# A change to a kernel

A Trainium2 kernel in raw Bass for eight cores. Each change is traced through the code before it is run; then its result is given, and at the end why.

## The inputs

From the reference program:

~~~python
D_MODEL = 1024
BATCH = 16
SEQ = 2048
DEPTH = 2
N_EVEN = (DEPTH + 1) // 2
N_ODD = DEPTH // 2
MIX_HALF = D_MODEL // 2
HGRN_HEADS = 4
HGRN_DK = 128
HGRN_DV = MIX_HALF // HGRN_HEADS
HGRN_CHUNK = 64
HGRN_K = HGRN_HEADS * HGRN_DK
HGRN_V = HGRN_HEADS * HGRN_DV
SGU_GROUPS = 4
SGU_CH = MIX_HALF // SGU_GROUPS
SGU_CHUNK = 128
CONV_CH = MIX_HALF
CONV_WIDTH = 31
MLA_HEADS = 4
MLA_NOPE = 128
MLA_ROPE = 64
MLA_V = 128
MLA_Q_RANK = 384
MLA_KV_RANK = 256
ATTN_BLOCK = 128
ROPE_THETA = 10000.0
D_FF = -(-8 * D_MODEL // (3 * 256)) * 256
EPS = 1e-6
IN_EVEN = 2 * HGRN_K + 2 * HGRN_V + 2 * MIX_HALF
IN_ODD = 2 * CONV_CH + MLA_Q_RANK + MLA_KV_RANK + MLA_ROPE
F32 = jnp.float32
def setup_inputs(seed: int = 0) -> dict:
    key = jax.random.key(seed)
    ks = iter(jax.random.split(key, 32))
    def dense(shape, fan_in):
        return jax.random.normal(next(ks), shape, F32) * fan_in ** -0.5
    def gain(shape):
        return 1.0 + 0.02 * jax.random.normal(next(ks), shape, F32)
    def bias(shape):
        return 0.02 * jax.random.normal(next(ks), shape, F32)
    x = jax.random.normal(next(ks), (BATCH, SEQ, D_MODEL), F32)
    offsets = jax.random.randint(next(ks), (BATCH, 1), 0, 4096, dtype=jnp.int32)
    positions = offsets + jnp.arange(SEQ, dtype=jnp.int32)[None, :]
    return {
        "x": x,
        "positions": positions,
        "mix_norm": gain((DEPTH, D_MODEL)),
        "ffn_norm": gain((DEPTH, D_MODEL)),
        "ffn_gate": dense((DEPTH, D_MODEL, D_FF), D_MODEL),
        "ffn_up": dense((DEPTH, D_MODEL, D_FF), D_MODEL),
        "ffn_down": dense((DEPTH, D_FF, D_MODEL), D_FF),
        "w_in_even": dense((N_EVEN, D_MODEL, IN_EVEN), D_MODEL),
        "w_out_even": dense((N_EVEN, D_MODEL, D_MODEL), D_MODEL),
        "hgrn_lb_logits": jax.random.normal(next(ks), (N_EVEN + 1, HGRN_K), F32),
        "hgrn_gnorm": gain((N_EVEN, HGRN_V)),
        "sgu_ln_g": gain((N_EVEN, MIX_HALF)),
        "sgu_ln_b": bias((N_EVEN, MIX_HALF)),
        "sgu_w": 0.5 * dense((N_EVEN, SGU_GROUPS, SGU_CHUNK, SGU_CHUNK), SGU_CHUNK),
        "sgu_b": gain((N_EVEN, SGU_GROUPS, SGU_CHUNK)),
        "w_in_odd": dense((N_ODD, D_MODEL, IN_ODD), D_MODEL),
        "w_out_odd": dense((N_ODD, D_MODEL, D_MODEL), D_MODEL),
        "conv_w": dense((N_ODD, CONV_WIDTH, CONV_CH), CONV_WIDTH),
        "conv_b": bias((N_ODD, CONV_CH)),
        "conv_ln_g": gain((N_ODD, CONV_CH)),
        "conv_ln_b": bias((N_ODD, CONV_CH)),
        "mla_q_norm": gain((N_ODD, MLA_Q_RANK)),
        "mla_w_uq": dense((N_ODD, MLA_Q_RANK, MLA_HEADS * (MLA_NOPE + MLA_ROPE)), MLA_Q_RANK),
        "mla_kv_norm": gain((N_ODD, MLA_KV_RANK)),
        "mla_w_ukv": dense((N_ODD, MLA_KV_RANK, MLA_HEADS * (MLA_NOPE + MLA_V)), MLA_KV_RANK),
        "final_norm": gain((D_MODEL,)),
    }
~~~

## The kernel

This version passes the check below. Parts that the changes do not touch are left out, as marked.

~~~python
import numpy as np
from contextlib import ExitStack
import concourse.bass as bass
import concourse.mybir as mybir
from concourse.bass_utils import run_bass_kernel_spmd
F32 = mybir.dt.float32
BF16 = mybir.dt.bfloat16
I32 = mybir.dt.int32
AF = mybir.ActivationFunctionType
ALU = mybir.AluOpType
AX = mybir.AxisListType
NCORES = 8
SEQ = 2048
D = 1024
DFF = 2816
T = 512
NSUB = T // 128
NTILE = SEQ // T
NT = 2 * NTILE
NST = 2 * NT
NCH = DFF // 128
NG = 6
EPS = 1e-6
ATT_SCALE = 192.0 ** -0.5
NWF = 6
NWM = 6
NF = D // 128
NCV = 8
NEX = 5
WBLK = 2048
# ... lines 31 to 33 left out
    def add(name, n):
        nonlocal off
        lay[name] = (off, n)
        off += n
# ... lines 38 to 55 left out
COLS, NCOL = _col_layout()
def _fm(v, nchunk):
    return np.ascontiguousarray(np.asarray(v, np.float32).reshape(nchunk, 128).T)
def att_order(j):
    return list(range(j * NSUB, j * NSUB + NSUB)) + list(range(0, j * NSUB))
def down_steps(p):
    out = []
    for cb in range(2):
        for kg in range(NG):
            for f in range(4):
                piece = [("D", p, cb, kg, f)]
                if kg == NG - 1 and p < NT:
                    piece.append(("st", p, 4 * cb + f))
                elif p >= NT and cb == 1 and kg == 0:
                    piece.append(("nq", "o", p, f))
                out.append(piece)
    return out
def flat(pieces):
    return [st for piece in pieces for st in piece]
def final_steps(p):
    return ([("nq", "o", p, f) for f in range(4, NF)] + [("ns", "o", p)], [("nr", "o", p)], [("nh", "o", p, f) for f in range(NF)])
def attention_steps(s, pieces):
    order = [(h, kb) for h in range(4) for kb in att_order(s % NTILE)]
    n, last = len(order), att_order(s % NTILE)[-1]
    S = [("S", s) + o for o in order]
# ... lines 81 to 93 left out
def out_steps(s):
    out = []
    for f in range(NF):
        out.append(("y", s, f // 4, f % 4))
        if f:
            out.append(("nq", "F", s, f - 1))
    return out + [("nq", "F", s, NF - 1), ("ns", "F", s)]
def slot_steps(s):
    p = s - 1
    out = []
    up = [("F", p, ch) for ch in range(NCH)] if p >= 0 else []
    mixing, nxt = s < NST, s + 1 < NST
    def F(n):
        for _ in range(n):
            if up:
                out.append(up.pop(0))
    def nF(what, *fs):
        if p >= 0:
            out.extend((what, "F", p) + ((f,) if f is not None else ()) for f in fs or (None,))
    def nm(what, *fs):
        if nxt:
            out.extend((what, "m", s + 1) + ((f,) if f is not None else ()) for f in fs or (None,))
    def xm():
        if nxt:
            out.extend(("xm", s + 1, f) for f in range(NF))
    def add(name, *ks):
        out.extend((name, s, k) for k in ks)
    def y():
        if p >= 0:
            out.extend(out_steps(p))
    def mixed(pieces, every):
        new = [list(piece) for piece in pieces]
        for f in range(NF):
            new[every * (f + 1) - 1] += ([("nh", "m", s + 1, f)] if nxt else []) + [("xy", s, f)]
        return new
    down = down_steps(p) if p >= 0 else []
    if not mixing:
        y()
        nF("nr")
        nF("nh", *range(NF))
        F(NCH)
        return out + flat(down) + [st for part in final_steps(p) for st in part]
    if s == 0:
# ... lines 137 to 163 left out
    if s < NT:
# ... lines 165 to 204 left out
        nm("ns")
        F(NCH)
        nm("nr")
        out.extend(flat(mixed(down, 3)))
# ... lines 209 to 252 left out
    add("mv", 0)
    F(NCH)
    out.extend(attention_steps(s, mixed(down, 2)))
    if s == NST - 1:
        out.extend(st for part in final_steps(p) for st in part)
    return out
def psum_uses(step):
    what, s = step[0], step[1]
# ... lines 261 to 270 left out
    if what in ("Pf", "Pi", "Pg", "Pq", "Pv", "Pu", "po", "pn", "z", "kt"):
# ... lines 272 to 279 left out
    if what in ("cq", "ck", "kr", "kn", "vt"):
# ... lines 281 to 297 left out
def att_index(s, h, kb):
    order = att_order(s % NTILE)
    return h * len(order) + order.index(kb)
def mixer_blocks(s):
    if s < NT:
        ends = [("Pf", 1), ("Pf", 3), ("Pi", 3), ("Pi", 3), ("Pg", 1), ("Pg", 3), ("Pq", 1), ("Pq", 3),
                ("Pv", 3), ("Pv", 3), ("Pu", 1), ("Pu", 3)]
        sizes = [WBLK] * 16
    else:
        ends = [("a", 1), ("a", 1), ("a", 3), ("a", 3), ("cq", 1), ("ck", 0), ("kr", 0), ("qr", 3), ("qr", 3), ("vt", 3)]
        ends += [("cv", g) for g in range(NCV)]
        sizes = [WBLK] * 7 + [1536, 1536] + [WBLK] * (1 + NCV + 4)
    ends = ends + [("y", 0, 3), ("y", 0, 3), ("y", 1, 3), ("y", 1, 3)]
    return [(i, n, (s,) + e) for i, (n, e) in enumerate(zip(sizes, ends))]
def ffn_blocks(p):
    out = []
    for b in range(NCH // 2):
        out.append((2 * b, WBLK, (p, "g", 2 * b + 1)))
        out.append((2 * b + 1, WBLK, (p, "u", 2 * b + 1)))
    for cb in range(2):
        for kg in range(NG):
            out.append((NCH + cb * NG + kg, WBLK if kg < NG - 1 else WBLK // 2, (p, "d", cb, 3) if kg == NG - 1 else None))
    return out
NBF = NCH + 2 * NG
NBM0, NBM1 = 16, 14 + NCV
class Sig:
    def __init__(self, nc, es, name, n):
        self.sem = es.enter_context(nc.semaphore(name))
        self.n = n
    def at(self, t, k=0):
        return self.sem, t * self.n + k + 1
class Use:
    def __init__(self, n, tile, fsem, dsem):
        self.ps = tile
        self.fsem = fsem
        self.dsem = dsem
        self.free = (dsem, n)
        self.full = (fsem, n + 1)
        self.empty = (dsem, n + 1)
def build_program():
    nc = bass.Bass("TRN2", target_bir_lowering=False)
    def din(name, shape, dt=F32):
        return nc.dram_tensor(name, list(shape), dt, kind="ExternalInput").ap()
# ... lines 341 to 346 left out
    scanm_d = din("scan_mask", [1, T])
    wmix_d = [din("wmix0", [NBM0, 128, WBLK]), din("wmix1", [NBM1, 128, WBLK])]
    wffn_d = din("wffn", [2, NBF, 128, WBLK])
    out_d = nc.dram_tensor("out", [NT, NF, 128, T], F32, kind="ExternalOutput").ap()
    mid_d = nc.dram_tensor("mid", [NT, NF, 128, T], F32, kind="Internal").ap()
    xv = [x_d, mid_d]
    wmixb_d = [nc.dram_tensor("wmixb%d" % l, [n, 128, WBLK], BF16, kind="Internal").ap() for l, n in enumerate((NBM0, NBM1))]
    wffnb_d = nc.dram_tensor("wffnb", [2, NBF, 128, WBLK], BF16, kind="Internal").ap()
    es = ExitStack()
    with es:
        def sb(name, shape, dt):
            return es.enter_context(nc.sbuf_tensor("sb_" + name, list(shape), dt))
        def semaphore(name):
            return es.enter_context(nc.semaphore(name))
        def sig(name, n):
            return Sig(nc, es, name, n)
        psum = [es.enter_context(nc.psum_tensor("ps%d" % i, [128, 512], F32)) for i in range(8)]
        bank_full = [semaphore("bank%d_full" % i) for i in range(8)]
        bank_empty = [semaphore("bank%d_empty" % i) for i in range(8)]
        U = {}
        counts = [0] * 8
        ring = att_ring = 0
        starts = [("nr", "m", 0)]
        for step in starts + [st for s in range(NST + 1) for st in slot_steps(s)]:
            for key, bank in psum_uses(step):
                if bank is None:
                    bank = 4 + ring % 4
                    ring += 1
                elif bank == "att":
                    bank = (4, 5, 7)[att_ring % 3]
                    att_ring += 1
                U[key] = Use(counts[bank], psum[bank], bank_full[bank], bank_empty[bank])
                counts[bank] += 1
        cols = sb("cols", [128, NCOL], F32)
        def col(name, i=0, n=1):
            o, _ = COLS[name]
            return cols[:, o + i:o + i + n]
        consts = sb("consts", [128, 3, 128], BF16)
        ident = consts[:, 0, :]
        maskHG = consts[:, 1, :]
        maskAT = consts[:, 2, :]
        onesb = sb("onesb", [128, 128], BF16)
        ones2 = sb("ones2", [128, 128], BF16)
        onesd = sb("onesd", [128, 128], BF16)
        xr = sb("xr", [128, NF, T], F32)
        xn = sb("xn", [128, NF, T], F32)
        acc = sb("acc", [128, T], F32)
        sq = [sb("sq%d" % i, [128, T], F32) for i in range(2)]
        sum_hi, sum_lo = sq[0][:].bitcast(BF16)[:, 0:T], sq[0][:].bitcast(BF16)[:, T:2 * T]
        hTm = sb("hTm", [128, 8, T], BF16)
        hTF = sb("hTF", [128, 8, T], BF16)
        act_t = sb("act", [128, NCH, T], BF16)
        mixT = sb("mixT", [128, 8, T], BF16)
        gb = [sb("gb%d" % i, [128, T], BF16) for i in range(4)]
        wF = [sb("wF%d" % i, [128, WBLK], BF16) for i in range(NWF)]
        wM = [sb("wM%d" % i, [128, WBLK], BF16) for i in range(NWM)]
        lbc = sb("lbc", [128, 8], F32)[:]
        arena = sb("arena", [128, 35000], BF16)
        def views():
            at = 0
            def cut(shape, dt):
                nonlocal at
                n = 2 * int(np.prod(shape)) if dt != BF16 else int(np.prod(shape))
                v = arena[:, at:at + n]
                at += n
                assert at <= 35000, at
                if dt != BF16:
                    v = v.bitcast(dt)
                if len(shape) == 2:
                    v = v.rearrange("p (a b) -> p a b", b=shape[1])
                return v
            return cut
        cut = views()
        F1, F2, F3 = cut([4, T], F32), cut([4, T], F32), cut([4, T], F32)
        qP = cut([4, T], BF16)
        kP = cut([4, T], BF16)
        ug = kP
        kTM = cut([4, 512], BF16)
        vnb = kTM
        iTM = cut([4, 512], BF16)
        gg = cut([4, T], BF16)
        sbf_raw = cut([8 * 512], BF16)
        SBF = sbf_raw.rearrange("p (a b) -> p a b", b=512)
        zt = sbf_raw.bitcast(F32).rearrange("p (a b) -> p a b", b=512)
        Zb = [cut([512], F32) for _ in range(2)]
        Wt = cut([512], F32)
        scanm = cut([T], F32)
        sgubias = cut([512], F32)
        sguw = cut([4, 128], BF16)
        BMID, DG, GE = cut([4, 8], F32), cut([4, 8], F32), cut([4, 8], F32)
        E30 = cut([4], F32)
        sums, sumsq, mean, msq = cut([16], F32), cut([16], F32), cut([16], F32), cut([16], F32)
        rstd16, nmr = cut([16], F32), cut([16], F32)
        mhalf16 = cut([16], F32)
        act_raw = act_t[:].rearrange("p a b -> p (a b)")
        v0 = act_raw[:, 0:4096].bitcast(F32).rearrange("p (a b) -> p a b", b=512)
        ug0, vnb0 = act_t[:, 8:12, :], act_t[:, 12:16, :]
        zt0 = act_raw[:, 8192:10240].bitcast(F32).rearrange("p (a b) -> p a b", b=512)
        vsq0 = act_raw[:, 10240:11264].bitcast(F32)
        def gating(s):
            return (v0, ug0, vnb0, zt0) if s == 0 else (F3, ug, vnb, zt)
        def osq(h):
            return F2[:, h, 0:256].bitcast(BF16)
        cut = views()
        Kn = cut([4, SEQ], BF16)
        kr = cut([SEQ], BF16)
        Vc = cut([SEQ // 128, 512], BF16)
        HG = cut([NCV, 16 + T // 2], BF16)
        CSN = cut([T], F32)
        cq_raw = cut([5 * 512], BF16)
        cqb = cq_raw[:, 0:1536].rearrange("p (a b) -> p a b", b=512)
        ckb = cq_raw[:, 1536:2560].rearrange("p (a b) -> p a b", b=512)
        ex = [cq_raw[:, i * 512:(i + 1) * 512] for i in range(NEX)]
        Mq, Mk = cut([T], F32), cut([T], F32)
        rkv = cut([4], F32)
        qnT, qrT = cut([4, T], BF16), cut([4, T], BF16)
        rz = [cut([T], F32) for _ in range(2)]
        oc, orc = cut([T], F32), cut([T], F32)
        dacc = (CSN, Mq)
        den_hi, den_lo = Mk.bitcast(BF16)[:, 0:T], Mk.bitcast(BF16)[:, T:2 * T]
        cvF = hTm[:].rearrange("p a b -> p (a b)").bitcast(F32).rearrange("p (a b) -> p a b", b=T)
        wF_in = [semaphore("wF%d_loaded" % i) for i in range(NWF)]
        wM_in = [semaphore("wM%d_loaded" % i) for i in range(NWM)]
        xn_in = [semaphore("xn%d_loaded" % i) for i in range(NF)]
        stored = [semaphore("xr%d_stored" % i) for i in range(NF)]
        wF_kept = [semaphore("wF%d_kept" % i) for i in range(NWF)]
        wM_kept = [semaphore("wM%d_kept" % i) for i in range(NWM)]
        cols_in = semaphore("cols_loaded")
        scanm_in = semaphore("scan_mask_loaded")
        sgub_in = semaphore("sgu_bias_loaded")
        ident_in = semaphore("consts_loaded")
        sguw_in = semaphore("sgu_w_loaded")
        sguw_masked = semaphore("sgu_w_masked")
        pos_in = semaphore("pos_loaded")
        setup_dve = semaphore("setup_dve")
        setup_act = semaphore("setup_act")
        dve_step = semaphore("dve_step")
        act_step = semaphore("act_step")
        pool_step = semaphore("pool_step")
        squared = sig("norm_squared", NF)
        added = sig("norm_added", NF - 1)
        split = sig("norm_sum_split", 1)
        rstd_s = sig("norm_rstd", 1)
        normed = sig("norm_scaled", NF)
        wd_part = sig("down_block_used", 2 * (NG - 1))
        lnf = sig("log_f", 4)
        omf = sig("one_minus_sig", 4)
        scanned = sig("scanned", 4)
        edges = sig("chunk_edges", 1)
        centred = sig("centred", 4)
        decay = sig("decay_exps", 3)
        kp_s = sig("k_decayed", 4)
        zstate = sig("state_decayed", 9)
        sbf = sig("state_copied", 8)
        vstat = sig("v_var", 1)
        vrs = sig("v_rstd", 1)
        vnm = sig("v_nmr", 1)
        vn_s = sig("v_normed", 16)
        orst = sig("o_rstd", 4)
        omul = sig("o_normed", 4)
        mixo = sig("mix_hgrn", 4)
        mixg = sig("mix_gated", 4)
        turns = sig("rope_turns", 1)
        rope = sig("rope_table", 1)
        ropeq = sig("rope_table_scaled", 1)
        pos_used = sig("pos_copied", 1)
        krd = sig("k_rope", 2)
        qkr = sig("qkv_rstd", 3)
        hist = sig("conv_history", 1)
        crst = sig("conv_rstd", 1)
        cnorm = sig("conv_normed", 4)
        mixc = sig("mix_conv", 4)
        mixd = semaphore("mix_conv_moved")
        exd = sig("exp_masked", 16)
        pvd = semaphore("values_added")
        dadd = semaphore("denominators_added")
        dsplit = sig("denominator_split", 4)
        rec = sig("softmax_recip", 4)
        mixa = sig("mix_attn", 4)
        steps = [("xm", 0, f) for f in range(NF)] + [("nq", "m", 0, f) for f in range(NF)] + [("ns", "m", 0), ("nr", "m", 0)]
        steps += [("nh", "m", 0, f) for f in range(NF)] + [st for s in range(NST + 1) for st in slot_steps(s)]
        xn_no, norm_no = {}, {}
        xn_user = [[] for _ in range(NF)]
        for st in steps:
            if st[0] in ("xm", "xy"):
                xn_no[st] = len(xn_user[st[2]])
                xn_user[st[2]].append(st)
            elif st[0] == "ns":
                norm_no[st[1:]] = len(norm_no)
        fblocks = [(p, b) for p in range(NST) for b in range(NBF)]
        mblocks = []
        for s in range(NST + 1):
            lead = 0 if s == NST else 4 if s < NT else 6
            if s < NST:
                mblocks += [(s, b) for b in range(lead)]
            if s:
                first = 12 if s - 1 < NT else 10 + NCV
                mblocks += [(s - 1, first + b) for b in range(4)]
            if s == 0:
                mblocks += [(s, b) for b in (8, 9, 10, 11, 4, 5, 6, 7)]
            elif s < NST:
                mblocks += [(s, b) for b in range(lead, 12 if s < NT else 10 + NCV)]
        fno = {k: i for i, k in enumerate(fblocks)}
        mno = {k: i for i, k in enumerate(mblocks)}
        f_kept, m_kept = {}, {}
        for blocks, kept, n_ring in ((fblocks, f_kept, NWF), (mblocks, m_kept, NWM)):
            count = [0] * n_ring
            for i, (s, _) in enumerate(blocks):
                if s % NT == 0:
                    count[i % n_ring] += 1
                    kept[i] = 16 * count[i % n_ring]
        nkb_of = [(s % NTILE) * NSUB + NSUB for s in range(NST)]
        pv_base = {s: sum(4 * nkb_of[i] for i in range(NT, s)) for s in range(NT, NST + 1)}
        def xn_free(key):
            what, s, f = key
            return normed.at(norm_no["m", s], f) if what == "xm" else U[s, "y", f // 4, f % 4].empty
        def xn_ready(key):
            return xn_in[key[2]], 16 * (xn_no[key] + 1)
        def fw(p, b):
            n = fno[p, b]
            return wF[n % NWF], (wF_in[n % NWF], 16 * (n // NWF + 1))
        def mw(s, b):
            n = mno[s, b]
            return wM[n % NWM], (wM_in[n % NWM], 16 * (n // NWM + 1))
        def phases(v):
            return v.rearrange("p (m r) -> p r m", r=2)
        def norm_x(kind, f):
            return xn[:, f, :] if kind == "m" else xr[:, f, :]
        def pv_index(s, h, kb):
            return pv_base[s] + att_index(s, h, kb)
        def ends(st):
            what, s = st[0], st[1]
            if what == "F" and st[2] % 2:
                return [("F", fno[s, 2 * (st[2] // 2) + k], U[s, nm, st[2]].full) for k, nm in enumerate("gu")]
            if what == "D" and st[4] == 3:
                cb, kg = st[2:4]
                return [("F", fno[s, NCH + cb * NG + kg], U[s, "d", cb, 3].full if kg == NG - 1 else wd_part.at(s, cb * (NG - 1) + kg))]
            nm = {"ga": "a", "uq": "qr"}.get(what, what)
            if nm in ("Pf", "Pi", "Pg", "Pq", "Pv", "Pu", "a", "cq", "ck", "kr", "qr", "vt", "cv", "y"):
                return [("M", mno[s, b], U[end].full) for b, (_, _, end) in enumerate(mixer_blocks(s)) if end == (s, nm) + st[2:]]
            return []
        def pv_index(s, h, kb):
            return pv_base[s] + att_index(s, h, kb)
        def pe_program(pe):
            def mm(out, lhsT, rhs, st, sp):
                return pe.matmul(out, lhsT=lhsT, rhs=rhs, start=st, stop=sp, skip_group_check=True)
            def fm(u, blk, c, rhs, nk=8, width=256, rows=None):
                for k in range(nk):
                    if rows is not None:
                        pe.wait_ge(*normed.at(rows, k))
                    i = mm(u.ps[:, :], blk[:, k * width + c:k * width + c + 128], rhs[:, k, :], k == 0, k == nk - 1)
                return i
            def tm(u, halves, lhs, sub):
                for k in range(8):
                    i = mm(u.ps[:, :], lhs[:, k, sub * 128:(sub + 1) * 128], halves[k // 4][:, k % 4 * 512:k % 4 * 512 + 512], k == 0, k == 7)
                return i
            def norm_sum(kind, s):
                u = U[s, "t" + kind]
                pe.wait_ge(*u.free)
                pe.wait_ge(*split.at(norm_no[kind, s]))
                mm(u.ps[:, :], onesd[:], sum_hi, True, False)
                mm(u.ps[:, :], onesd[:], sum_lo, False, True).then_inc(u.fsem, 1)
            def gate_up(p, ch):
                for k, nm in enumerate(("g", "u")):
                    blk, ready = fw(p, 2 * (ch // 2) + k)
                    u = U[p, nm, ch]
                    pe.wait_ge(*u.free)
                    pe.wait_ge(*ready)
                    fm(u, blk, ch % 2 * 128, hTF, rows=norm_no["F", p] if ch == 0 and k == 0 else None).then_inc(u.fsem, 1)
            def down(p, cb, kg, f):
                blk, ready = fw(p, NCH + cb * NG + kg)
                u = U[p, "d", cb, f]
                nk = 4 if kg < NG - 1 else 2
                if kg == 0:
                    pe.wait_ge(*u.free)
                if f == 0:
                    pe.wait_ge(*ready)
                    if cb == 0:
                        pe.wait_ge(*U[p, "u", 4 * kg + nk - 1].empty)
                for k in range(nk):
                    ch = 4 * kg + k
                    i = mm(u.ps[:, :], blk[:, k * 512 + f * 128:k * 512 + f * 128 + 128], act_t[:, ch, :], ch == 0, ch == NCH - 1)
                if kg == NG - 1:
                    i.then_inc(u.fsem, 1)
                elif f == 3:
                    i.then_inc(wd_part.sem, 1)
            def out_proj(s, cb, f):
                b0 = 12 if s < NT else 10 + NCV
                if cb == 0 and f == 0:
                    if s < NT:
                        pe.wait_ge(*mixo.at(s, 3))
                        pe.wait_ge(*mixg.at(s, 3))
                    else:
                        pe.wait_ge(mixd, 64 * (s - NT + 1))
                        pe.wait_ge(*mixa.at(s - NT, 3))
                u = U[s, "y", cb, f]
                pe.wait_ge(*u.free)
                for kh in range(2):
                    blk, ready = mw(s, b0 + 2 * cb + kh)
                    pe.wait_ge(*ready)
                    for k in range(4):
                        i = mm(u.ps[:, :], blk[:, k * 512 + f * 128:k * 512 + f * 128 + 128], mixT[:, 4 * kh + k, :], kh + k == 0, kh + k == 4)
                i.then_inc(u.fsem, 1)
            def project(s, what, k, b, c):
                u = U[s, what, k]
                blk, ready = mw(s, b)
                pe.wait_ge(*u.free)
                pe.wait_ge(*ready)
                fm(u, blk, c, hTm, rows=norm_no["m", s] if k == 0 and what in ("Pf", "gt") else None).then_inc(u.fsem, 1)
            def project_tokens(s, what, sub, b):
                u = U[s, what, sub]
                pe.wait_ge(*u.free)
                halves = []
                for kh in range(2):
                    blk, ready = mw(s, b + kh)
                    pe.wait_ge(*ready)
                    halves.append(blk)
                tm(u, halves, hTm, sub).then_inc(u.fsem, 1)
            def layer0(s, what, k):
                if what == "su" and k == 0:
                    u = U[-1, "w"]
                    pe.wait_ge(*u.free)
                    pe.wait_ge(sguw_masked, 1)
                    mm(u.ps[:, :], onesb[:], sguw.rearrange("p g t -> p (g t)"), True, True).then_inc(u.fsem, 1)
# ... lines 671 to 797 left out
            def scores(s, h, kb):
                j = s % NTILE
                qsl = slice(max(0, kb - j * NSUB) * 128, T)
                ksl = slice(kb * 128, (kb + 1) * 128)
                u = U[s, "S", h, kb]
                pe.wait_ge(*u.free)
                if h == 0:
                    pe.wait_ge(*U[s, "qr", 3].empty)
                    pe.wait_ge(*U[s, "kn", 3].empty)
                    pe.wait_ge(*krd.at(s - NT, 1))
                mm(u.ps[:, qsl], Kn[:, h, ksl], qnT[:, h, qsl], True, False)
                mm(u.ps[:, qsl], kr[:, ksl], qrT[:, h, qsl], False, True).then_inc(u.fsem, 1)
# ... lines 810 to 829 left out
            def denominator(s, h):
                u = U[s, "den", h]
                pe.wait_ge(*u.free)
                pe.wait_ge(*dsplit.at(s - NT, h))
                mm(u.ps[:, :], onesb[:], den_hi, True, False)
                mm(u.ps[:, :], onesb[:], den_lo, False, True).then_inc(u.fsem, 1)
# ... lines 836 to 858 left out
        def act_program(act):
            n_step = 0
            def step(ins):
                nonlocal n_step
                n_step += 1
                ins.then_inc(act_step, 1)
                return n_step
            def a(out, in_, func, **kw):
                return act.activation(out=out, in_=in_, func=func, **kw)
            def square(kind, s, f):
                n = norm_no[kind, s]
                if kind == "m":
                    act.wait_ge(*xn_ready(("xm", s, f)))
                else:
                    act.wait_ge(*U[s, "y" if kind == "F" else "d", f // 4, f % 4].empty)
                if f == 0 and n:
                    act.wait_ge(*normed.at(n - 1, NF - 1))
                if f >= 3:
                    act.wait_ge(*added.at(n, f - 3))
                a(sq[f % 2][:] if f else acc[:], norm_x(kind, f), AF.Square).then_inc(squared.sem, 1)
            def norm_rstd(kind, s):
                u = U[s, "t" + kind]
                act.wait_ge(*u.full)
                a(acc[:], u.ps[:, :], AF.Ln, bias=col("eps")).then_inc(u.dsem, 1)
                act.wait_ge(*u.empty)
                a(acc[:], acc[:], AF.Exp, scale=-0.5).then_inc(rstd_s.sem, 1)
            def gate(p, ch):
                u = U[p, "g", ch]
                act.wait_ge(*u.full)
                n = p * NCH + ch
                if n >= 4:
                    act.wait_ge(*U[(n - 4) // NCH, "u", (n - 4) % NCH].empty)
                a(gb[n % 4][:], u.ps[:, :], AF.Silu).then_inc(u.dsem, 1)
            def layer0(s, what, k):
                u = U.get((s, what, k))
                if what == "Pf":
                    if s and k == 0:
                        act.wait_ge(*mixo.at(s - 1, 3))
                    act.wait_ge(*u.full)
# ... lines 898 to 918 left out
                elif what == "sp":
                    if s and k == 0:
                        act.wait_ge(*mixg.at(s - 1, 3))
                    for c in (2 * k, 2 * k + 1):
# ... lines 923 to 1021 left out
            def reciprocal(s, h):
                t = s - NT
                u = U[s, "den", h]
                act.wait_ge(*u.full)
                if h:
                    act.wait_ge(*mixa.at(t, h - 1))
                elif t:
                    act.wait_ge(*mixa.at(t - 1, 3))
                a(orc, u.ps[:, :], AF.Ln).then_inc(u.dsem, 1)
                act.wait_ge(*u.empty)
                a(orc, orc, AF.Exp, scale=-1.0).then_inc(rec.sem, 1)
# ... lines 1033 to 1054 left out
        def dve_program(dve):
            n_step = 0
            def step(ins):
                nonlocal n_step
                n_step += 1
                ins.then_inc(dve_step, 1)
                return n_step
            def tt(out, in0, in1, op):
                return dve.tensor_tensor(out=out, in0=in0, in1=in1, op=op)
            def ts(out, in0, s1, op0, s2=None, op1=None):
                if op1 is None:
                    return dve.tensor_scalar(out=out, in0=in0, scalar1=s1, scalar2=None, op0=op0)
                return dve.tensor_scalar(out=out, in0=in0, scalar1=s1, scalar2=s2, op0=op0, op1=op1)
            def stt(out, in0, scalar, in1, op0, op1):
                return dve.scalar_tensor_tensor(out=out, in0=in0, scalar=scalar, in1=in1, op0=op0, op1=op1)
            def add_square(kind, s, f):
                n = norm_no[kind, s]
                if f:
                    dve.wait_ge(*squared.at(n, f))
                    if f > 1:
                        dve.wait_ge(*added.at(n, f - 2))
                    tt(acc[:], acc[:], sq[f % 2][:], ALU.add).then_inc(added.sem, 1)
            def split_sum(kind, s):
                n = norm_no[kind, s]
                dve.wait_ge(*added.at(n, NF - 2))
                k = step(dve.tensor_copy(out=sum_hi, in_=acc[:]))
                dve.wait_ge(dve_step, k)
                tt(sum_lo, acc[:], sum_hi, ALU.subtract).then_inc(split.sem, 1)
            def scale(kind, s, f):
                n = norm_no[kind, s]
                dve.wait_ge(*rstd_s.at(n))
                if kind == "m" and s > NT:
                    dve.wait_ge(*mixc.at(s - 1 - NT, 3))
                nm = "finn" if kind == "o" else ("mixn%d" if kind == "m" else "ffnn%d") % (s // NT)
                dst = {"m": hTm, "F": hTF, "o": xr}[kind]
                stt(dst[:, f, :], norm_x(kind, f), col(nm, f), acc[:], ALU.mult, ALU.mult).then_inc(normed.sem, 1)
            def gated(p, ch):
                ug_, uu = U[p, "g", ch], U[p, "u", ch]
                dve.wait_ge(*uu.full)
                dve.wait_ge(*ug_.empty)
                tt(act_t[:, ch, :], gb[(p * NCH + ch) % 4][:], uu.ps[:, :], ALU.mult).then_inc(uu.dsem, 1)
            def down(p, cb, kg, f):
                if kg == NG - 1:
                    u = U[p, "d", cb, f]
                    dve.wait_ge(*u.full)
                    tt(xr[:, 4 * cb + f, :], u.ps[:, :], xr[:, 4 * cb + f, :], ALU.add).then_inc(u.dsem, 1)
            def out_proj(s, cb, f):
                i = 4 * cb + f
                u = U[s, "y", cb, f]
                dve.wait_ge(*xn_ready(("xy", s, i)))
                if s:
                    dve.wait_ge(stored[i], 16 * s)
                dve.wait_ge(*u.full)
                if s < NT:
                    tt(xr[:, i, :], u.ps[:, :], xn[:, i, :], ALU.add).then_inc(u.dsem, 1)
                else:
                    tt(phases(xr[:, i, :]), u.ps[:, :].rearrange("p (r m) -> p r m", r=2), phases(xn[:, i, :]), ALU.add).then_inc(u.dsem, 1)
# ... lines 1112 to 1137 left out
            def layer0(s, what, k):
                u = U.get((s, what, k))
                if what == "su" and k == 0:
                    dve.wait_ge(sguw_in, 16)
                    dve.wait_ge(ident_in, 16)
# ... lines 1143 to 1152 left out
                elif what == "Pf":
                    if s and k == 0:
                        dve.wait_ge(*mixo.at(s - 1, 3))
                    dve.wait_ge(*u.empty)
# ... lines 1157 to 1236 left out
            def layer1(s, what, k):
# ... lines 1238 to 1291 left out
                elif what == "kn":
                    dve.wait_ge(*u.full)
                    dve.wait_ge(*qkr.at(t, 1))
                    tt(Kn[:, k, tok], u.ps[:, :], Mk, ALU.mult).then_inc(u.dsem, 1)
                elif what == "cv" and k == NCV - 1:
                    dve.wait_ge(*U[s, "cv", k].full)
                    dve.tensor_copy(out=HG[:, :, 0:16], in_=HG[:, :, T // 2:T // 2 + 16]).then_inc(hist.sem, 1)
                elif what == "l1":
                    u = U[s, "c2"]
                    dve.wait_ge(*U[s, "cm"].empty)
                    n = step(tt(Mk[:, 0:256], Mq[:, 0:256], Mq[:, 0:256], ALU.mult))
                    dve.wait_ge(*u.full)
                    dve.wait_ge(dve_step, n)
                    stt(Mk[:, 0:256], u.ps[:, 0:256], 1.0 / 512, Mk[:, 0:256], ALU.mult, ALU.subtract).then_inc(u.dsem, 1)
                    for c in range(4):
                        v = cvF[:, c, :].rearrange("p (h m) -> p h m", h=2)
                        step(tt(v, v, Mq[:, 0:256].unsqueeze(1).to_broadcast([128, 2, 256]), ALU.subtract))
                elif what == "l2":
                    dve.wait_ge(*crst.at(t))
                    dve.wait_ge(dve_step, n_step)
                    for c in range(4):
                        v = cvF[:, c, :].rearrange("p (h m) -> p h m", h=2)
                        tt(v, v, Mk[:, 0:256].unsqueeze(1).to_broadcast([128, 2, 256]), ALU.mult).then_inc(cnorm.sem, 1)
            def mask(s, h, kb):
                j = s % NTILE
                if kb >= j * NSUB:
                    s0 = kb - j * NSUB
                    dsl = slice(s0 * 128, (s0 + 1) * 128)
                    e = ex[pv_index(s, h, kb) % NEX]
                    dve.wait_ge(*U[s, "S", h, kb].empty)
                    tt(e[:, dsl], e[:, dsl], maskAT, ALU.mult).then_inc(exd.sem, 1)
            def add_exps(s, h, kb):
                j = s % NTILE
                qsl = slice(max(0, kb - j * NSUB) * 128, T)
                i = pv_index(s, h, kb)
                if kb >= j * NSUB:
                    dve.wait_ge(*exd.at(s - NT, h * 4 + kb - j * NSUB))
                else:
                    dve.wait_ge(*U[s, "S", h, kb].empty)
                d = dacc[h % 2]
                if kb == att_order(j)[0]:
                    if h >= 2:
                        dve.wait_ge(*dsplit.at(s - NT, h - 2))
                    elif h == 0:
                        dve.wait_ge(*U[s, "qr", 3].empty)
                    dve.tensor_copy(out=d, in_=ex[i % NEX]).then_inc(dadd, 1)
                else:
                    dve.wait_ge(dadd, i)
                    tt(d[:, qsl], d[:, qsl], ex[i % NEX][:, qsl], ALU.add).then_inc(dadd, 1)
            def split_denominator(s, h):
                t = s - NT
                u = U[s, "o", h]
                dve.wait_ge(*u.full)
                if h:
                    dve.wait_ge(*mixa.at(t, h - 1))
                elif t:
                    dve.wait_ge(*mixa.at(t - 1, 3))
                dve.tensor_copy(out=oc, in_=u.ps[:, :]).then_inc(u.dsem, 1)
                if h:
                    dve.wait_ge(*U[s, "den", h - 1].full)
                dve.wait_ge(dadd, pv_base[s] + nkb_of[s] * (h + 1))
                n = step(dve.tensor_copy(out=den_hi, in_=dacc[h % 2]))
                dve.wait_ge(dve_step, n)
                tt(den_lo, dacc[h % 2], den_hi, ALU.subtract).then_inc(dsplit.sem, 1)
            def attention_out(s, h):
                dve.wait_ge(*rec.at(s - NT, h))
                dve.wait_ge(*U[s, "o", h].empty)
                if h == 0:
                    dve.wait_ge(mixd, 64 * (s - NT + 1))
                tt(mixT[:, 4 + h, :].rearrange("p (r m) -> p r m", r=2), phases(oc), phases(orc), ALU.mult).then_inc(mixa.sem, 1)
            dve.memset(onesb[:], 1.0).then_inc(setup_dve, 1)
            for r in range(2):
                for r2 in range(2):
                    dve.memset(ones2[64 * r:64 * r + 64, 64 * r2:64 * r2 + 64], 1.0 if r == r2 else 0.0)
            dve.memset(onesd[:], 1.0 / D).then_inc(setup_dve, 1)
            dve.wait_ge(cols_in, 16)
            tt(lbc[:, 0:4], col("l0", 0, 4), col("l1", 0, 4), ALU.subtract).then_inc(setup_dve, 1)
            dve.memset(mhalf16, -0.5).then_inc(setup_dve, 1)
            dve.wait_ge(setup_act, 1)
            for st in steps:
                what = st[0]
                if what == "nq":
                    add_square(*st[1:])
                elif what == "ns":
                    split_sum(*st[1:])
                elif what == "nh":
                    scale(*st[1:])
                elif what == "F":
                    gated(*st[1:])
                elif what == "D":
                    down(*st[1:])
                elif what == "y":
                    out_proj(*st[1:])
                elif what == "S":
                    mask(*st[1:])
                elif what == "V":
                    add_exps(*st[1:])
                elif what == "ds":
                    split_denominator(*st[1:])
                elif what == "om":
                    attention_out(*st[1:])
                elif what in ("xm", "xy", "nr", "st", "dn", "mv"):
                    pass
                elif st[1] < NT:
                    layer0(st[1], what, st[2])
                else:
                    layer1(st[1], what, st[2])
        def pool_program(pool):
            n_step = 0
            def step(ins):
                nonlocal n_step
                n_step += 1
                ins.then_inc(pool_step, 1)
                return n_step
            def load_ffn(i):
                p, b = fblocks[i]
                row, n, _ = ffn_blocks(p)[b]
                dst, (sem, _) = fw(p, b)
                src = (wffnb_d if i not in f_kept else wffn_d)[p // NT, row, :, 0:n]
                if i - NWF in f_kept:
                    pool.wait_ge(wF_kept[i % NWF], f_kept[i - NWF])
                pool.dma_start(out=dst[:, 0:n], in_=src).then_inc(sem, 16)
            def load_mix(i):
                s, b = mblocks[i]
                row, n, _ = mixer_blocks(s)[b]
                dst, (sem, _) = mw(s, b)
                src = (wmixb_d if i not in m_kept else wmix_d)[s // NT][row, :, 0:n]
                if i - NWM in m_kept:
                    pool.wait_ge(wM_kept[i % NWM], m_kept[i - NWM])
                pool.dma_start(out=dst[:, 0:n], in_=src).then_inc(sem, 16)
            def next_blocks(st):
                for ring, i, done in ends(st):
                    if ring == "F" and i + NWF < len(fblocks):
                        pool.wait_ge(*done)
                        load_ffn(i + NWF)
                    elif ring == "M" and i + NWM < len(mblocks):
                        pool.wait_ge(*done)
                        load_mix(i + NWM)
            pool.wait_ge(*xn_ready(("xm", 0, 3)))
            load_mix(0)
            pool.wait_ge(*xn_ready(("xm", 0, NF - 1)))
            for i in range(1, NWM):
                load_mix(i)
            pool.dma_start(out=consts[:], in_=consts_d).then_inc(ident_in, 16)
            pool.dma_start(out=sguw, in_=sguw_d).then_inc(sguw_in, 16)
            pool.wait_ge(setup_dve, 4)
            for st in steps:
                what = st[0]
                if what == "kp":
                    if st[1] == 0:
                        for i in range(NWF):
                            load_ffn(i)
                elif what == "vs":
                    pool.wait_ge(*vstat.at(st[1]))
                    i = step(pool.tensor_scalar(out=sumsq, in0=sumsq, scalar1=EPS, scalar2=None, op0=ALU.add))
                    pool.wait_ge(pool_step, i)
                    pool.tensor_tensor(out=rstd16, in0=sumsq, in1=mhalf16, op=ALU.pow).then_inc(vrs.sem, 1)
                elif what not in ("nq", "ns", "nr", "nh", "xm", "xy", "st"):
                    next_blocks(st)
        def sp_program(sp):
            def keep_mix(i):
                if i in m_kept:
                    s, b = mblocks[i]
                    row, n, _ = mixer_blocks(s)[b]
                    blk, ready = mw(s, b)
                    sp.wait_ge(*ready)
                    sp.dma_start(out=wmixb_d[s // NT][row, :, 0:n], in_=blk[:, 0:n]).then_inc(wM_kept[i % NWM], 16)
            def keep_ffn(i):
                if i in f_kept:
                    p, b = fblocks[i]
                    row, n, _ = ffn_blocks(p)[b]
                    blk, ready = fw(p, b)
                    sp.wait_ge(*ready)
                    sp.dma_start(out=wffnb_d[p // NT, row, :, 0:n], in_=blk[:, 0:n]).then_inc(wF_kept[i % NWF], 16)
            def load_x(key):
                what, s, f = key
                if xn_no[key]:
                    sp.wait_ge(*xn_free(xn_user[f][xn_no[key] - 1]))
                if s >= NT:
                    sp.wait_ge(stored[f], 16 * (s - NT + 1))
                sp.dma_start(out=xn[:, f, :], in_=xv[s // NT][s % NT, f]).then_inc(xn_in[f], 16)
            sp.dma_start(out=cols[:], in_=cols_d).then_inc(cols_in, 16)
            for f in range(NF):
                load_x(("xm", 0, f))
            sp.dma_start(out=scanm, in_=scanm_d.partition_broadcast(128)).then_inc(scanm_in, 16)
            sp.dma_start(out=sgubias, in_=sgubias_d.partition_broadcast(128)).then_inc(sgub_in, 16)
            keep_mix(0)
            keep_mix(1)
            for st in steps:
                what = st[0]
                if st == ("F", 0, 0):
                    keep_ffn(0)
                    keep_ffn(1)
                for ring, i, _ in ends(st):
                    if ring == "F":
                        keep_ffn(i + 2)
                    else:
                        keep_mix(i + 2)
                if what in ("xm", "xy") and st[:2] != ("xm", 0):
                    load_x(st)
                elif what == "mv":
                    t = st[1] - NT
                    sp.wait_ge(*mixc.at(t, 3))
                    for r in range(2):
                        for half in range(2):
                            sp.dma_start(out=mixT[64 * half:64 * half + 64, 0:4, 256 * r:256 * r + 256],
                                         in_=mixT[64 * r:64 * r + 64, 4:8, 256 * half:256 * half + 256]).then_inc(mixd, 16)
                elif what == "st":
                    _, p, f = st
                    sp.wait_ge(*U[p, "d", f // 4, f % 4].empty)
                    sp.dma_start(out=mid_d[p, f], in_=xr[:, f, :]).then_inc(stored[f], 16)
                elif what == "nh" and st[1] == "o":
                    _, _, p, f = st
                    sp.wait_ge(*normed.at(norm_no["o", p], f))
                    sp.dma_start(out=out_d[p - NT, f], in_=xr[:, f, :]).then_inc(stored[f], 16)
                elif what == "ga" and st[2] == 0:
                    t = st[1] - NT
                    if t:
                        sp.wait_ge(*mixa.at(t - 1, 3))
                    else:
                        sp.wait_ge(*mixo.at(NT - 1, 3))
                        sp.wait_ge(*mixg.at(NT - 1, 3))
                    seq, j = divmod(t, NTILE)
                    sp.dma_start(out=Mq.bitcast(I32), in_=pos_d[seq:seq + 1, j * T:(j + 1) * T].partition_broadcast(128)).then_inc(pos_in, 16)
            for f in range(NF):
                sp.wait_ge(stored[f], 16 * NST)
        with nc.Block() as block:
            block.tensor(pe_program)
            block.scalar(act_program)
            block.vector(dve_program)
            block.gpsimd(pool_program)
            block.sync(sp_program)
    return nc, None
def _block(w):
    k = w.shape[0] // 128
    out = np.zeros((128, WBLK), np.float32)
    out[:, 0:k * w.shape[1]] = w.reshape(k, 128, w.shape[1]).transpose(1, 0, 2).reshape(128, k * w.shape[1])
    return out
def _cols256(w):
    return [_block(w[:, c:c + 256]) for c in range(0, w.shape[1], 256)]
def _rows512(w):
    return [_block(w[r:r + 512]) for r in range(0, w.shape[0], 512)]
def _twice(v):
    v = np.asarray(v, np.float32).reshape(NCV, 64).T
    return np.concatenate([v, v])
def _conv_blocks(w):
    out = np.zeros((NCV, 2, 64, 16, 2, 64), np.float32)
    c = np.arange(64)
    for i in range(16):
        for r in range(2):
            for q in range(2):
                j = 2 * i + r - q
                if 0 <= j < 31:
                    out[:, r, c, i, q, c] = w[j].reshape(NCV, 64)
    return list(out.reshape(NCV, 128, WBLK))
def _host_shared(inp):
    f = lambda a: np.ascontiguousarray(np.asarray(a, dtype=np.float32))
    cols = np.zeros((128, NCOL), np.float32)
    def put(name, arr):
        o, n = COLS[name]
        cols[:, o:o + n] = arr
    put("mixn0", _fm(inp["mix_norm"][0], 8))
    put("mixn1", _fm(inp["mix_norm"][1], 8))
    put("ffnn0", _fm(inp["ffn_norm"][0], 8))
    put("ffnn1", _fm(inp["ffn_norm"][1], 8))
    put("l0", _fm(inp["hgrn_lb_logits"][0], 4))
    put("l1", _fm(inp["hgrn_lb_logits"][1], 4))
    put("gnorm", _fm(inp["hgrn_gnorm"][0], 4))
    put("sgulg", _fm(inp["sgu_ln_g"][0], 4))
    put("sgulb", _fm(inp["sgu_ln_b"][0], 4))
    put("convb", _twice(inp["conv_b"][0]))
    put("clng", _twice(inp["conv_ln_g"][0]))
    put("clnb", _twice(inp["conv_ln_b"][0]))
    put("qnorm", _fm(inp["mla_q_norm"][0], 3))
    put("kvnorm", _fm(inp["mla_kv_norm"][0], 2))
# ... lines 1567 to 1601 left out
    for l in range(2):
        gate, up, down = f(inp["ffn_gate"][l]), f(inp["ffn_up"][l]), f(inp["ffn_down"][l])
        for b in range(NCH // 2):
            wffn += _cols256(gate[:, b * 256:(b + 1) * 256]) + _cols256(up[:, b * 256:(b + 1) * 256])
        for cb in range(2):
# ... lines 1607 to 1609 left out
    return {
# ... lines 1611 to 1614 left out
        "wmix0": np.stack(wmix0), "wmix1": np.stack(wmix1),
        "wffn": np.stack(wffn).reshape(2, NBF, 128, WBLK),
    }
_PROG = {}
def kernel(**inputs):
    x = np.asarray(inputs["x"], np.float32)
    pos = np.asarray(inputs["positions"], np.int32)
    shared = _host_shared(inputs)
    if "full" not in _PROG:
        _PROG["full"] = build_program()[0]
    nc = _PROG["full"]
# ... lines 1626 to 1635 left out
~~~

## The check

Each version is built for the chip and then run in the instruction-level simulator with its race detector on. The run must end, and the outputs must be finite and agree with the reference within bounds. A version can fail by a data race, a semaphore race, a deadlock, NaN or inf, wrong values, a read of memory that it has not written, or a refusal by the build. The simulator fills memory that was never written with NaN and refuses most reads of bytes that still belong to an earlier tile.

## Change 1, to the kernel above

~~~diff
--- before.py
+++ after.py
@@ -477,6 +477,7 @@
         ident_in = semaphore("consts_loaded")
         sguw_in = semaphore("sgu_w_loaded")
         sguw_masked = semaphore("sgu_w_masked")
+        w1_cast = semaphore("layer1_weights_cast")
         pos_in = semaphore("pos_loaded")
         setup_dve = semaphore("setup_dve")
         setup_act = semaphore("setup_act")
@@ -552,7 +553,7 @@
         for blocks, kept, n_ring in ((fblocks, f_kept, NWF), (mblocks, m_kept, NWM)):
             count = [0] * n_ring
             for i, (s, _) in enumerate(blocks):
-                if s % NT == 0:
+                if s == 0:
                     count[i % n_ring] += 1
                     kept[i] = 16 * count[i % n_ring]
         nkb_of = [(s % NTILE) * NSUB + NSUB for s in range(NST)]
@@ -1410,6 +1411,8 @@
                 src = (wffnb_d if i not in f_kept else wffn_d)[p // NT, row, :, 0:n]
                 if i - NWF in f_kept:
                     pool.wait_ge(wF_kept[i % NWF], f_kept[i - NWF])
+                if (p, b) == (NT, 0):
+                    pool.wait_ge(w1_cast, 16 * (NBM1 + NBF))
                 pool.dma_start(out=dst[:, 0:n], in_=src).then_inc(sem, 16)
             def load_mix(i):
                 s, b = mblocks[i]
@@ -1418,7 +1421,14 @@
                 src = (wmixb_d if i not in m_kept else wmix_d)[s // NT][row, :, 0:n]
                 if i - NWM in m_kept:
                     pool.wait_ge(wM_kept[i % NWM], m_kept[i - NWM])
+                if (s, b) == (NT, 0):
+                    pool.wait_ge(w1_cast, 16 * (NBM1 + NBF))
                 pool.dma_start(out=dst[:, 0:n], in_=src).then_inc(sem, 16)
+            def cast_layer1(k):
+                if k < NBM1:
+                    pool.dma_start(out=wmixb_d[1][k], in_=wmix_d[1][k]).then_inc(w1_cast, 16)
+                elif k < NBM1 + NBF:
+                    pool.dma_start(out=wffnb_d[1, k - NBM1], in_=wffn_d[1, k - NBM1]).then_inc(w1_cast, 16)
             def next_blocks(st):
                 for ring, i, done in ends(st):
                     if ring == "F" and i + NWF < len(fblocks):
@@ -1448,6 +1458,8 @@
                     pool.tensor_tensor(out=rstd16, in0=sumsq, in1=mhalf16, op=ALU.pow).then_inc(vrs.sem, 1)
                 elif what not in ("nq", "ns", "nr", "nh", "xm", "xy", "st"):
                     next_blocks(st)
+                    if what == "F" and 1 <= st[1] < NT - 2 and (st[2] % 2 or not st[2]):
+                        cast_layer1((st[1] - 1) * (NCH // 2 + 1) + (st[2] + 1) // 2)
         def sp_program(sp):
             def keep_mix(i):
                 if i in m_kept:
~~~

### Trace

1. The hunks, in order.
- `w1_cast` is a new semaphore.
- `if s == 0:` narrows `f_kept` and `m_kept`. Each use follows: load source, load wait, `keep_mix`, `keep_ffn`.
- `load_ffn` waits `w1_cast` at `(p, b) == (NT, 0)`.
- `load_mix` waits `w1_cast` at `(s, b) == (NT, 0)`, and `cast_layer1(k)` adds DRAM-to-DRAM DMAs into `wmixb_d[1]` and `wffnb_d[1]`.
- The Pool loop calls `cast_layer1` on some "F" steps.

2. Constants. NTILE = 2048/512 = 4, NT = 8, NST = 16, NCH = 22, NG = 6, NBF = 22 + 12 = 34, NBM0 = 16, NBM1 = 14 + 8 = 22. The awaited value is 16 * (22 + 34) = 896.

3. Are exactly 56 casts issued? The guard is `1 <= st[1] < NT - 2`, so p = 1..5. `(st[2] % 2 or not st[2])` admits ch = 0, 1, 3, ..., 21, twelve steps. The index is (p-1) * 12 + (ch+1)//2.
- p=1: ch=0 gives 0, ch=1 gives 1, ch=3 gives 2, ch=21 gives 11.
- p=2, ch=0: 12. p=3: 24..35.
- p=5: 48..59.

Indices 0..59 come once each. k = 0..21 goes to `wmixb_d[1][k]`, k = 22..55 to `wffnb_d[1, 0..33]`, and 56..59 match neither branch. That is 56 increments of 16, total 896, equal to the wait.

4. Does every F step with p = 1..5 exist? F(p) belongs to slot p+1, so slots 2..6, all with s < NT. Part of that branch is left out. The printed `F(NCH)` before `flat(mixed(down, 3))` pops whatever is left of `up`, so all 22 come out once. The Pool loop sends "F" to `elif what not in ("nq", ...)`, since "F" is neither "kp" nor "vs". Norm steps carry "F" in st[1], not st[0], so they do not match. The count holds.

5. Could Pool reach a `w1_cast` wait before it has issued all the casts, and so hang itself? For the FFN, `fblocks` index of (8,0) is 8 * 34 = 272. It is loaded by `load_ffn(i + NWF)` with i = 266, which is (7, 28), a down block of p = 7 in slot 8. The last cast (p=5, ch=13, k = 48+7 = 55) is in slot 6. For the mixer, s = 8 has lead 6 and opens with (8,0). Just before it stand (7,4)..(7,11), so the load comes with (7,6), whose end is ("Pq", 1) of s = 7. That is a slot 7 step, after slot 6 in `steps`. Pool has issued all 56 before either wait, and the DMAs depend on nothing further. No cycle.

6. Does a single wait order the other layer 1 reads? In `mblocks`, (8,0) precedes every other block with s >= 8. Loads go out as `i + NWM`, with ends taken in step order. If omitted steps made ends come out of list order, a (8,b) load could precede (8,0); the suspicion needs the printed order. The early s = 7 ends are read through `ends`, whose step placement for layer 0 is partly left out. Even so, such a load would be triggered by a block of slot 7, with the last of the casts issued in slot 6 but not known complete. The end list in `mixer_blocks` puts (7,6) and (7,7) both at ("Pq", 1) and ("Pq", 3), in number order, with Pv and Pu after. `mblocks` is the order of use of a ring whose slots refill six behind, so for these slot 7 ends the printed design likely makes end order the list order. For `fblocks`, (7,28) ends at ("d" block cb=1, kg=0), and later kg follow in `down_steps`. Every later layer 1 load is therefore issued by Pool after the wait.

7. Is one semaphore for 56 concurrent DMAs safe? The Trainium skill's DMA page warns that two DMAs in flight sharing a semaphore can meet a partial threshold with mixed increments. Here both waits ask for 896, the sum of all increments, which nothing short of all completions reaches. There is no clear and no later increment. The wait precedes the dependent issue, as that page requires.

8. Who writes the bytes read from layer 1 copies? `src = (wffnb_d if i not in f_kept else wffn_d)[p // NT, row, :, 0:n]` now reads bf16 for every p >= 8. Each cast writes a full [128, 2048] row; reads take 2048, 1536 or 1024 columns of it. Rows 0..21 and 0..33 are all covered. Sources are external inputs stacked from full blocks.

9. Is there another writer of those copies? `keep_mix` begins with `if i in m_kept`, and `m_kept` now contains only s = 0 blocks, so its row is in `wmixb_d[0]`. `keep_ffn` likewise. No write overlaps a cast. Layer 0 copies sit in a different tensor or a different first index.

10. The removed keeps at s = 8 read `wF`/`wM` slots, and `if i - NWF in f_kept` guarded the refill against that read. With no keep there is no reader beyond PE, and `pool.wait_ge(*done)` covers PE. Layer 0 counts are unchanged: `count` rises in list order, and s = 0 comes first, so `kept[i]` for fblocks 0..33 is as before. Reads of (1, b) follow Pool's wait for keep b, at i = b + 6; block (0,0) was awaited at i = 6, for example.

11. Did the lost `sp.wait_ge(*ready)` also order anything else on SP? SP's remaining DMAs in the step loop each have explicit waits, among them `load_x` on `xn_free` and `stored`, "st" on `U[p, "d", ...].empty`, and the move on `mixc`. The position load into `Mq` matters most: arena elements 24192 to 25216 lie in layer 0's `sbf_raw` (22528 to 26624), holding SBF or zt. It waits `mixo.at(NT - 1, 3)` and `mixg.at(NT - 1, 3)`. The uses of SBF and zt that feed those results precede them; the producing lines are left out. Those two explicit waits do not rest on the keeps.

12. Is the new DMA legal? It casts F32 to BF16, both sides DRAM. The skill's DMA page ties a cast to SWDGE, and it is issued from `pool`. Shapes match, [128, 2048] each, with the last dim contiguous. The rounding is the same F32 to BF16 cast as in the former load, so values do not move.

13. Resources: no SBUF or PSUM growth. Semaphores come to roughly 110, against the 256 on the core, of which some are reserved. A value of 896 is below 1456, the top that `wF_in` reaches already (544 blocks over 6 slots, times 16).

14. Weighing. The riskiest new access is Pool's read of `wmixb_d[1]` row 0 at (8,0) after 56 unordered casts. `pool.wait_ge(w1_cast, 16 * (NBM1 + NBF))` closes it, with the count exact and the casts issued one slot earlier. What remains is the builder's acceptance of a casting DRAM-to-DRAM DMA, for which no printed line gives a refusal. The forecast is a pass.

Verdict before the run: it passes the check (chance of passing: 88 in 100).

### Result

The version passed the check. It also gave the right result on a Trainium2 chip.

## Why change 1 passed

A near version deadlocked:

~~~text
DeadlockException: Deadlock detected!
simulate(): machine quiescent with 5 timeline(s) still parked — deadlock:
  Core 0: PL waits for an instruction of its own.
  Core 0: PL is stuck at I-34077 (EventSemaphore, just before kernel.py:1426): layer1_weights_cast (Sem162) is 880 and must be >= 896. PL I-34085 (DMACopy, kernel.py:1431) would add 16, but comes 8 instructions after this wait, on the same engine.
  Core 0: PE is stuck at I-8000 (EventSemaphore, just before kernel.py:593): wF0_loaded (Sem116) is 560 and must be >= 576. PL I-34082 (DMACopy, kernel.py:1416) would add 16, but comes 5 instructions after I-34077, where PL is stuck; 55 more instructions would add to it.
[cut]
~~~

From that version to this one:

~~~diff
--- before.py
+++ after.py
@@ -1459,6 +1459,6 @@
                 elif what not in ("nq", "ns", "nr", "nh", "xm", "xy", "st"):
                     next_blocks(st)
-                    if what == "F" and 1 <= st[1] < NT - 1 and st[2] % 2:
-                        cast_layer1((st[1] - 1) * (NCH // 2) + st[2] // 2)
+                    if what == "F" and 1 <= st[1] < NT - 2 and (st[2] % 2 or not st[2]):
+                        cast_layer1((st[1] - 1) * (NCH // 2 + 1) + (st[2] + 1) // 2)
         def sp_program(sp):
             def keep_mix(i):
~~~

The easiest place to break is Pool's own order. `load_mix` waits for `16 * (NBM1 + NBF)` = 16 * 56 = 896 before block (8,0). That block follows (7,4) to (7,11) in `mblocks`, so it is loaded six places behind, at the end of (7,6), `("Pq", 1)` of s = 7, a slot 7 step.

The near version used `(st[1] - 1) * (NCH // 2) + st[2] // 2`, eleven casts per p. Casts 0 to 54 belong to p = 1 to 5, and k = 55 to p = 6, ch = 1, also in slot 7. Its message fits: 55 * 16 = 880 against 896, with the missing DMACopy I-34085 eight instructions after the wait I-34077 on the same engine. PE stuck on `wF0_loaded` follows from Pool, since I-34082 also comes after I-34077.

The passing line makes twelve per p, `NCH // 2 + 1`, so k = 55 falls at p = 5, ch = 13, in slot 6, before any slot 7 step. The rule, from the code and the message: one in-order queue must issue every increment before it waits on their sum. Waiting for the full sum also meets the Trainium skill's DMA warning about shared semaphores, as no partial count reaches 896.

The trace in hindsight. Step 5 decided it: the last cast at p = 5, ch = 13, k = 48 + 7 = 55, in slot 6, ahead of the mixer wait in slot 7 and the FFN wait at (7,28) in slot 8.

Step 4 leaned on the printed `F(NCH)` beside left-out lines. Step 6 inferred from the ring that the slot 7 ends follow list order. Step 8 leaned on the partly left-out `_host_shared`, and step 11 on unseen producers of SBF and zt.

The result settles the doubt of step 14 for this program: the build accepted the casting DRAM-to-DRAM DMA, and the chip gave the right result.

To carry over. When one engine both issues a batch of DMAs and waits for their summed count, place the last issue and the first wait in that engine's program order, including loads that run several ring slots ahead of their use.
